# A change to a kernel

A Trainium2 kernel in raw Bass. Each change is traced through the code before it is run; then its result is given, and at the end why.

## The inputs

From the reference program:

~~~python
D_MODEL = 1024
BATCH = 1
SEQ = 2048
DEPTH = 1
ATTN_HEADS = 16
ATTN_KV_HEADS = 4
ATTN_HEAD_DIM = 64
ATTN_WIDTH = ATTN_HEADS * ATTN_HEAD_DIM
KV_WIDTH = ATTN_KV_HEADS * ATTN_HEAD_DIM
WINDOW = 128
ATTN_BLOCK = 128
ROPE_THETA = 10000.0
REC_HEADS = 8
REC_KEY_DIM = 128
REC_VAL_DIM = 128
REC_KEY_WIDTH = REC_HEADS * REC_KEY_DIM
REC_WIDTH = REC_HEADS * REC_VAL_DIM
REC_CHUNK = 64
EPS = 1e-6
D_MIX = ATTN_WIDTH + REC_WIDTH
IN_SPLITS = (ATTN_WIDTH, KV_WIDTH, KV_WIDTH, ATTN_WIDTH,
             REC_KEY_WIDTH, REC_KEY_WIDTH, REC_WIDTH, REC_WIDTH)
IN_WIDTH = sum(IN_SPLITS)
kernel_name = "hymba_swa_sink_hgrn2_adaln"
_drawn_inputs = setup_inputs
def setup_inputs(seed: int = 0) -> dict:
    key = jax.random.key(seed)
    ks = jax.random.split(key, 16)
    f32 = jnp.float32
    x = jax.random.normal(ks[0], (BATCH, SEQ, D_MODEL), f32)
    c = jax.random.normal(ks[1], (BATCH, D_MODEL), f32)
    positions = jnp.broadcast_to(jnp.arange(SEQ, dtype=jnp.int32), (BATCH, SEQ))
    norm_w = 1.0 + 0.02 * jax.random.normal(ks[2], (DEPTH, D_MODEL), f32)
    w_ada = jax.random.normal(ks[3], (DEPTH, D_MODEL, 3 * D_MODEL), f32) * D_MODEL ** -0.5
    b_ada = 0.02 * jax.random.normal(ks[4], (DEPTH, 3 * D_MODEL), f32)
    w_in = jax.random.normal(ks[5], (DEPTH, D_MODEL, IN_WIDTH), f32) * D_MODEL ** -0.5
    q_norm_w = 1.0 + 0.02 * jax.random.normal(ks[6], (DEPTH, ATTN_HEAD_DIM), f32)
    k_norm_w = 1.0 + 0.02 * jax.random.normal(ks[7], (DEPTH, ATTN_HEAD_DIM), f32)
    sinks = 0.5 * jax.random.normal(ks[8], (DEPTH, ATTN_HEADS), f32)
    rec_norm_w = 1.0 + 0.02 * jax.random.normal(ks[9], (DEPTH, REC_VAL_DIM), f32)
    lower_bounds = 0.1 * jax.random.normal(ks[10], (DEPTH + 1, REC_KEY_WIDTH), f32)
    w_out = jax.random.normal(ks[11], (DEPTH, D_MIX, D_MODEL), f32) * D_MIX ** -0.5
    return {"x": x, "c": c, "positions": positions, "norm_w": norm_w,
            "w_ada": w_ada, "b_ada": b_ada, "w_in": w_in, "q_norm_w": q_norm_w,
            "k_norm_w": k_norm_w, "sinks": sinks, "rec_norm_w": rec_norm_w,
            "lower_bounds": lower_bounds, "w_out": w_out}
def setup_inputs(seed=0):
    import zlib
    import numpy as np
    out = dict(_drawn_inputs(seed))
    spreads = {}
    factors = {'norm_w': 3.718, 'q_norm_w': 8.0, 'k_norm_w': 8.0, 'sinks': 200.0, 'rec_norm_w': 21.308}
    for name, (base, spread) in spreads.items():
        noise = np.random.default_rng([zlib.crc32(name.encode()), seed]).standard_normal(out[name].shape)
        drawn = base * np.exp(spread * noise) if base else spread * noise
        out[name] = __import__('jax').numpy.asarray(drawn.astype(out[name].dtype))
    for name, factor in factors.items():
        out[name] = (out[name] * factor).astype(out[name].dtype)
    return out
~~~

## The kernel

This version passes the check below. Parts that the changes do not touch are left out, as marked.

~~~python
from contextlib import ExitStack
import numpy as np
import concourse.bass as bass
from concourse import mybir
F32 = mybir.dt.float32
F32R = mybir.dt.float32r
I32 = mybir.dt.int32
ALU = mybir.AluOpType
ACT = mybir.ActivationFunctionType
AX_X = mybir.AxisListType.X
P = 128
D = 1024
KT = D // P
KH = KT // 2
SEQ = 2048
SEGS = 2
SEG = SEQ // SEGS
NBLK = SEG // P
HEADS, GROUPS, HD = 16, 4, 64
# ... lines 20 to 22 left out
RHEADS, RK = 8, 128
QUAD = 512
QUADS = SEG // QUAD
QB = QUAD // P
CH = 64
NCH = QUAD // CH
# ... lines 29 to 32 left out
HALF = 512
# ... lines 34 to 46 left out
GU = 2
GQ = KH * HALF
PRODS = 7
RING = 8
REC_T = RHEADS * QUADS
# ... lines 52 to 57 left out
AT_S = 2 * KT * SEG * 4
AT_RAW = AT_S + 3 * 2 * GQ * 4
AT_W = AT_RAW + 4 * GQ * 4
# ... lines 61 to 65 left out
def hybrid_layer(nc, x, cT, pos, norm_w, w_ada, b_cols, b_gate, w_in, qk_w, sinks, rec_w, lbT, w_out,
                 ident_d, masks_d, causal_d, freq_d, out, mixed_T, mixed, nat, x_T_d, a21_d, carry_k, carry_v):
    with ExitStack() as ctx:
        def sem(name):
            return ctx.enter_context(nc.semaphore(name))
        bank = [ctx.enter_context(nc.psum_tensor(f"bank{i}", [P, 512], F32)) for i in range(8)]
# ... lines 72 to 92 left out
        def place(at, name, shape, dt=F32):
            with ExitStack() as room:
                if at:
                    room.enter_context(nc.sbuf_tensor(f"{name}_below", [P, at // 4], F32))
                return room.enter_context(nc.sbuf_tensor(name, shape, dt))
        def row(at, *tensors):
            made = []
            for name, shape, dt in tensors:
                made.append(place(at, name, shape, dt))
                at += 4 * int(np.prod(shape[1:]))
            return made, at
        h_lo = place(0, "h_lo", [P, KT, SEG], F32R)
# ... lines 105 to 111 stand in the diff
            s_hi.append(place(at, f"s_hi{i}", [P, KH, QUAD], F32R))
            s_lo.append(place(at + GQ * 4, f"s_lo{i}", [P, KH, QUAD], F32R))
            s_f.append(place(at + GQ * 4, f"s_f{i}", [P, KH, QUAD]))
        B11, B12, B21, B22 = range(4)
        g_raw = [place(AT_RAW + q * GQ * 4, f"g_raw{q}", [P, KH, HALF]) for q in range(4)]
        g_hi, g_lo, g_t2 = [], [], []
        for i in range(2):
            at = AT_W + i * 2 * GQ * 4
# ... lines 120 to 127 stand in the diff
        w_hi = [place(AT_S, "w_hi0", [P, REG[0]], F32R), place(AT_S + 2 * 2 * GQ * 4, "w_hi1", [P, REG[1]], F32R)]
        w_lo = [place(AT_S + REG[0] * 4, "w_lo0", [P, REG[0]], F32R),
                place(AT_S + 2 * 2 * GQ * 4 + REG[1] * 4, "w_lo1", [P, REG[1]], F32R)]
        raw = [place(AT_RAW, "raw0", [P, REG[0]]), place(AT_RAW1, "raw1", [P, REG[1]])]
        rot = place(AT_ROT, "rot", [P, NBLK, 2, 2, HD])
        ang, turns, cosv, sinv = row(AT_RAW + REG[0] * 4, *((n, [P, NBLK, HD // 2], F32)
# ... lines 134 to 137 left out
        (wa_sum0, wa_sum1, c_bc, ones, diag_junk, mod_cols, b_col, norm_s, c_in, c_th, lb_in, lb_t), at = row(
            AT_W + 2 * GQ * 4, ("wa_sum0", [P, HALF], F32), ("wa_sum1", [P, HALF], F32), ("c_bc", [P, KT, P], F32),
            ("ones", [P, P], F32), ("diag_junk", [P, 4, P], F32), ("mod_cols", [P, 2 * KT], F32),
            ("b_col", [P, 2 * KT], F32), ("norm_s", [P, KT], F32), ("c_in", [P, KT], F32), ("c_th", [P, KT], F32),
            ("lb_in", [P, 2, RHEADS], F32), ("lb_t", [P, 4, RHEADS], F32))
# ... lines 143 to 158 left out
        made, at = row(AT_W, *sizes)
# ... lines 160 to 170 left out
        (chunk_keep, f_r, k_f, b_cum), at = row(AT_RAW + 2 * GQ * 4, *((n, [P, QUAD], F32) for n in
                                                                      ("chunk_keep", "f_r", "k_f", "b_cum")))
# ... lines 173 to 181 stand in the diff
            *((n, [P, QB, RK], F32) for n in ("a_T", "r_mix0", "r_mix1", "o_sq")))
        assert at <= AT_END - D * 4
        (xt0, xt1, o_ss, o_var, o_rinv), at = row(
            AT_ROT, ("xt0", [P, KH, P], F32), ("xt1", [P, KH, P], F32), ("o_ss", [P, 8], F32), ("o_var", [P, 8], F32),
            ("o_rinv", [P, 8], F32))
        (x_half, g_ones, ga_sum), at = row(at, ("x_half", [P, 8], F32), ("g_ones", [P, P], F32),
# ... lines 188 to 198 left out
        at = 2 * FT * D * 4
        (m_cols1, m_rows1, m_y), at = row(at, ("m_cols1", [P, ATT_F, P], F32), ("m_rows1", [P, RHEADS * RK], F32),
                                          ("m_y", [P, D], F32))
        assert at <= AT_W
        (m_cols0, m_rows0, m_hi0, m_hi1, m_lo0, m_lo1, xo0, xo1), at = row(
            AT_W, ("m_cols0", [P, ATT_F, P], F32), ("m_rows0", [P, RHEADS * RK], F32), ("m_hi0", [P, FT, P], F32R),
            ("m_hi1", [P, FT, P], F32R), ("m_lo0", [P, FT, P], F32R), ("m_lo1", [P, FT, P], F32R), ("xo0", [P, D], F32),
            ("xo1", [P, D], F32))
# ... lines 207 to 222 left out
        t1_ok, t2_ok, t3_ok, t4_ok = sem("t1_ok"), sem("t2_ok"), sem("t3_ok"), sem("t4_ok")
        xq_in = [sem(f"xq_in{q}") for q in range(3)]
        hmod_a, hmod_v = sem("hmod_a"), sem("hmod_v")
        hhi_ok, hop_ok = sem("hhi_ok"), sem("hop_ok")
        sums_ok = sem("sums_ok")
        a21_out, a21_in = sem("a21_out"), sem("a21_in")
        blk_ok = sem("blk_ok")
        p1_ok, comb_ok = sem("p1_ok"), sem("comb_ok")
        c11_ok = sem("c11_ok")
        nat_u2, nat_u3 = sem("nat_u2"), sem("nat_u3")
# ... lines 233 to 257 left out
        ak_ok, at_ok, knat_ok = sem("ak_ok"), sem("at_ok"), sem("knat_ok")
        u_ok, st_ok, o_ok = sem("u_ok"), sem("st_ok"), sem("o_ok")
# ... lines 260 to 279 left out
        def geq(eng, semaphore, v):
            if not isinstance(v, int) or v > 0:
                eng.wait_ge(semaphore, v)
# ... lines 283 to 300 left out
        def region(t, width):
            return t[:, 0:KT * width].rearrange("p (k n) -> p k n", k=KT)
# ... lines 303 to 309 stand in the diff
        X_STAGED = 16 * NBLK // 2
        def comb(n, kind, c):
            return 20 * n + kind[0] + kind[1] * c + 1
# ... lines 313 to 317 left out
        def w_use(s, r_index):
            return s * 8 + r_index
        block = ctx.enter_context(nc.Block())
        @block.sync
        def _(sp):
# ... lines 323 to 330 left out
            def load_quarter(n, q):
                at = ((n % GU) * 4 + q) * GQ
                sp.dma_start(g_raw[q][:].rearrange("p k n -> p (k n)"), w_in[:, at:at + GQ]).then_inc(raw_g[q], 16)
# ... lines 334 to 342 left out
            for dst, src in ((freq[:], freq_d), (pos_i[:], pos), (norm_s[:], norm_w), (b_col[:], b_cols),
                             (qk_wt[:], qk_w), (sink_bc[:], sinks), (rec_col[:], rec_w), (lb_in[:], lbT)):
                sp.dma_start(dst, src).then_inc(const_in, 16)
# ... lines 346 to 352 left out
            for dst, src in ((masks[:], masks_d), (causal[:], causal_d)):
                sp.dma_start(dst, src).then_inc(late_in, 16)
            def nat_out(tile, done, blk, h0):
                sp.dma_start(nat_b[blk, :, :, h0 * RK:(h0 + 2) * RK], tile[:].rearrange("p (a f) -> p a f", a=2)
                             ).then_inc(done, 16)
            def gemm_unit(s, u):
                n = s * GU + u
                b0, h0 = s * NBLK, 4 * u
                last = u == GU - 1
                if u == 0:
                    sp.wait_ge(hmod_a, s + 1)
                    sp.dma_start(a21_d[s], h_f[:, K1, T2]).then_inc(a21_out, 16)
# ... lines 365 to 368 left out
                if not last:
                    sp.wait_ge(wlo_ok, PRODS * n + 4)
                    load_quarter(n + 1, B11)
                    sp.wait_ge(wlo_ok, PRODS * n + 5)
                    load_quarter(n + 1, B12)
                else:
                    sp.wait_ge(wlo_ok, PRODS * n + 5)
                    load_att(0)
# ... lines 377 to 389 stand in the diff
                if not last:
                    sp.wait_ge(wlo_ok, PRODS * n + 7)
                    load_quarter(n + 1, B21)
                for c in range(4):
                    sp.wait_ge(comb_ok, comb(n, COMB_21, c))
                    nat_out(u3[c], nat_u3, b0 + 4 + c, h0)
            def gemm(s):
                for u in range(GU):
                    gemm_unit(s, u)
                done = (s + 1) * GU
                sp.wait_ge(nat_u2, 64 * done)
                sp.wait_ge(nat_u3, 128 * done)
                for c in range(3):
                    sp.wait_ge(nat_c[c], 16 * done * (2 if c == 0 else 1))
            def attention(s):
# ... lines 405 to 430 left out
                for r, fn in ((0, load_att), (1, load_att_b)):
                    sp.wait_ge(lo_ok[r], w_use(s, 0) * 2 + 2)
# ... lines 433 to 438 left out
                with sp.Fori(1, GROUPS - 1) as g:
                    for r, fn in ((0, load_att), (1, load_att_b)):
                        sp.wait_ge(lo_ok[r], g * 2 + (w_use(s, 0) * 2 + 2))
# ... lines 442 to 590 left out
        def _(pe):
# ... lines 592 to 611 left out
            def split_products(dst, pairs, first, last, **more):
                mm = None
                for m, (a, b) in enumerate(pairs):
                    mm = pe.matmul(dst, a, b, start=(first and m == 0), stop=(last and m == 2), **more)
                return mm
            def in_h(k0, t0):
                return lambda c, k: (h_hi[:, k0 + k, t0 + c * P:t0 + (c + 1) * P], h_lo[:, k0 + k, t0 + c * P:t0 + (c + 1) * P])
# ... lines 619 to 625 stand in the diff
                fresh = e not in (1, 5)
                if c == 0:
                    pe.wait_ge(wlo_ok, N + 1)
                    pe.wait_ge(hop_ok, (PRODS + 1) * s + e + 1)
                for k in range(KH):
                    ah, al = operand(c, k)
                    wh, wl = g_hi[N % 2][:, k, :], g_lo[N % 2][:, k, :]
                    mm = split_products(ring(n, at + c)[:, :], ((ah, wh), (ah, wl), (al, wh)), fresh and k == 0,
                                        k == KH - 1, skip_group_check=not fresh)
                mm.then_inc(blk_ok, 1)
# ... lines 636 to 642 stand in the diff
                    pe.wait_ge(x_ev_v, NBLK)
                elif s > 0:
                    done, count = ((fth_ok, 1), (qdec_ok, 1), (at_ok, QB), (knat_ok, 1))[c]
                    pe.wait_ge(done, count * s * REC_T)
                strassen(n, s, 0, c)
            def gemm_unit(s, u):
# ... lines 649 to 652 left out
                for c in range(4):
                    pe.wait_ge(p1_ok, 4 * n + c + 1)
                    strassen(n, s, 1, c)
                for c in range(4):
                    if u > 0:
                        pe.wait_ge(comb_ok, comb(n - 1, COMB_21, c))
# ... lines 659 to 664 left out
                for c in range(4):
                    pe.wait_ge(comb_ok, comb(n, COMB_U2, c))
                    strassen(n, s, 4, c)
                for c in range(4):
# ... lines 669 to 675 stand in the diff
                ah, al = h_hi[:, k, i * P:(i + 1) * P], h_lo[:, k, i * P:(i + 1) * P]
                return split_products(dst, ((ah, wh), (ah, wl), (al, wh)), k == 0, k == KT - 1)
            def project_cols(dst, r, c0, j, k):
                wh, wl = region(w_hi[r], 2 * RK)[:, k, c0:c0 + RK], region(w_lo[r], 2 * RK)[:, k, c0:c0 + RK]
                ah, al = h_hi[:, k, j * QUAD:(j + 1) * QUAD], h_lo[:, k, j * QUAD:(j + 1) * QUAD]
# ... lines 681 to 692 left out
            def project_f(s, h, j):
                r, use = unit_of(h)
                project(r, w_use(s, use), j == 0, lambda k: project_cols(bank[0][:, :], r, 0, j, k)).then_inc(rf_ok, 1)
            def project_q(s, h, j):
                r, use = unit_of(h)
                project(r, w_use(s, use), False, lambda k: project_cols(bank[1][:, :], r, RK, j, k)).then_inc(rq_ok, 1)
            def att_iter(s, g, i, first):
# ... lines 700 to 704 left out
                if head:
                    if first and i == NBLK // 2:
                        pe.wait_ge(hop_ok, (PRODS + 1) * (s + 1))
# ... lines 708 to 745 left out
                if one:
# ... lines 747 to 752 left out
                    for pair in range(0, GH, 2):
                        for m, (tq, tk) in enumerate(((qT_hi, kT_hi), (qT_hi, kT_lo), (qT_lo, kT_hi))):
                            for h in (pair, pair + 1):
                                lo = HD * (h % 2)
# ... lines 757 to 783 left out
            def outputs(T, t):
# ... lines 785 to 790 left out
                pe.wait_ge(st_ok, NCH * (T + 1))
# ... lines 792 to 797 left out
                mm.then_inc(o_ok, 1)
            def chunk_products(T, t):
# ... lines 800 to 809 left out
                mm.then_inc(ak_ok, 1)
            def chunk_states(s, T, t):
# ... lines 812 to 815 left out
                for c in range(NCH):
                    lo, q = CH * (c % 2), c // 2
# ... lines 818 to 820 left out
            def recurrence(s):
                for t in range(REC_T + 2):
# ... lines 823 to 839 left out
                    if t == REC_T and s + 1 < SEGS:
                        gemm_p1(s + 1, 0, 1)
                    if 1 <= t <= REC_T:
# ... lines 843 to 853 stand in the diff
                pe.wait_ge(comb_ok, 20 * GU * (s + 1))
                arrive(pe)
# ... lines 856 to 910 left out
        def _(act):
# ... lines 912 to 917 left out
            def copy_first(m):
                act.wait_ge(x_T, m + 1)
                act.activation(h_f[:, K1, tokens(m)], bank[2 + 2 * (m % 3)][:, :].rearrange("p (k t) -> p k t", k=KH),
                               ACT.Copy).then_inc(x_ev_a, 1)
# ... lines 922 to 928 left out
            act.activation(lb_t[:, 2:4, :], lb_t[:, 0:2, :], ACT.Exp).then_inc(pre_e, 1)
            def weights_hi(n, e):
# ... lines 931 to 948 stand in the diff
            def hi_a11(s):
                act.wait_ge(hmod_v, 3 * s + 1)
                hi(h_hi[:, K1, T1], a11_f[:])
            def hi_a12(s):
                act.wait_ge(hmod_v, 3 * s + 2)
                hi(h_hi[:, K2, T1], a12_f[:])
            def modulate_a21(s):
                if s > 0:
                    act.wait_ge(xq_in[2], 32)
                for k in range(KH):
# ... lines 959 to 979 stand in the diff
                    meet(act, next_phase(s - 1))
                for c in range(4):
# ... lines 982 to 989 stand in the diff
                    hi(s_hi[S4][:], s_f[S4][:])
                weights_hi(n, 5)
                if u == 0:
                    hi(h_hi[:, K2, T2], h_f[:, K2, T2])
                weights_hi(n, 6)
# ... lines 995 to 1005 stand in the diff
                size = size or REG[r]
                for half in (slice(0, size // 2), slice(size // 2, size)):
                    act.activation(w_hi[r][:, half], raw[r][:, half], ACT.Copy).then_inc(hi_ok[r], 1)
# ... lines 1009 to 1014 left out
            def att_iter(s, g, i, first):
# ... lines 1016 to 1028 left out
                if head:
# ... lines 1030 to 1036 left out
                    act.activation(vv[:, i + 1, :], bank[0][:, QW + HD:QKV], ACT.Copy).then_inc(v_read, 1)
                if one:
# ... lines 1039 to 1042 left out
                    act.activation(qT_hi[j % 2][:].rearrange("p a t -> p (a t)"), bank[4][:, 0:2 * P],
                                   ACT.Copy).then_inc(thi_ok, 1)
                    act.activation(kT_hi[:, j + 1, :], bank[4][:, 2 * P:3 * P], ACT.Copy).then_inc(thi_ok, 1)
# ... lines 1046 to 1060 left out
                if two:
# ... lines 1062 to 1065 left out
                    act.activation(pT[j % 2][:, 0:2, :, :].rearrange("p h a q -> p (h a q)"), bank[5][:, :],
                                   ACT.Copy).then_inc(pta_ok, 1)
# ... lines 1068 to 1079 left out
            def recurrence(s):
                for t in range(REC_T + 2):
# ... lines 1082 to 1094 left out
                    if t < REC_T:
                        act.wait_ge(rf_ok, T + 1)
                        geq(act, kout_ok, T)
                        geq(act, kinv_ok, T)
                        act.activation(k_f[:], bank[0][:, :], ACT.Tanh, scale=0.5).then_inc(fth_ok, 1)
                        act.wait_ge(fr_ok, T + 1)
                        act.activation(f_r[:], f_r[:], ACT.Ln, bias=head_par[:, h, 0:1]).then_inc(logf_ok, 1)
# ... lines 1102 to 1107 stand in the diff
                        act.wait_ge(rgs_ok, T if t <= REC_T else T - 1)
                        for q in range(QB):
# ... lines 1110 to 1119 left out
                    if s + 1 < SEGS:
                        if t in X_SQUARES:
                            geq(act, rgs_ok, T)
# ... lines 1123 to 1138 stand in the diff
                    gemm_unit(s, u)
                rotary_angles(s)
# ... lines 1141 to 1153 left out
            def m_rounded(n, b, first):
# ... lines 1155 to 1157 left out
                act.activation(m_hi[b][:, 0:ATT_F, :], m_cols[b][:], ACT.Copy).then_inc(mhi_ok, 1)
                for q in range(2):
                    act.wait_ge(mt_ok, n * 2 + (2 * b + q + 1))
                    at = ATT_F + 4 * q
                    act.activation(m_hi[b][:, at:at + 4, :].rearrange("p f t -> p (f t)"), bank[q][:, :],
                                   ACT.Copy).then_inc(mhi_ok, 1)
            for f in range(FT):
# ... lines 1165 to 1169 left out
                if f < ATT_F:
                    act.activation(wo_hi[:, f, :], wo_raw[:, f, :], ACT.Copy).then_inc(wohi_ok, 1)
# ... lines 1172 to 1178 left out
        def _(dve):
# ... lines 1180 to 1184 left out
            dve.scalar_tensor_tensor(c_act[:], c_th[:], 1.0, c_in[:], ALU.add, ALU.mult).then_inc(c_ready, 1)
# ... lines 1186 to 1206 left out
            dve.tensor_tensor(lb_t[:, 0:2, :], lb_in[:], lb_t[:, 2:3, :].to_broadcast([P, 2, RHEADS]),
                              ALU.subtract).then_inc(pre_v, 1)
            dve.tensor_copy(pos_f[:], pos_i[:]).then_inc(pre_v, 1)
            def mod_sum(t):
# ... lines 1211 to 1215 left out
                for k in range(1, KH):
                    dve.wait_ge(wa_sum_ok, KH * t + k)
                    dve.scalar_tensor_tensor(total, wa[t][:, k, :], c_act[:, k:k + 1], total,
                                             ALU.mult, ALU.add).then_inc(wa_sum_ok, 1)
# ... lines 1220 to 1229 left out
            dve.tensor_tensor(lb_t[:, 0, :], lb_t[:, 2, :], lb_t[:, 3, :], ALU.add).then_inc(pre_v, 1)
# ... lines 1231 to 1235 left out
            dve.tensor_scalar(head_par[:, :, 1], head_par[:, :, 0], -0.5, 0.5, ALU.mult, ALU.add).then_inc(pre_v, 1)
            dve.tensor_scalar(head_par[:, :, 2], head_par[:, :, 0], 0.5, -0.5, ALU.mult, ALU.add).then_inc(pre_v, 1)
# ... lines 1238 to 1247 left out
            dve.tensor_tensor(mod_b[:], mod_cols[:, 0:KT], b_col[:, 0:KT], ALU.add).then_inc(pre_v, 1)
            dve.tensor_tensor(mod_a[:], mod_cols[:, KT:2 * KT], b_col[:, KT:2 * KT], ALU.add).then_inc(pre_v, 1)
            dve.wait_ge(pre_v, 13)
# ... lines 1251 to 1258 stand in the diff
                dve.wait_ge(raw_g[B12], 16 * (n + 1))
# ... lines 1260 to 1266 stand in the diff
                dve.tensor_tensor(g_t2[N % 2][:], g_raw[B22][:], g_raw[B11][:], ALU.subtract).then_inc(t2_ok, 1)
            def weights_t3(n):
                dve.tensor_tensor(g_raw[B12][:], g_raw[B22][:], g_raw[B12][:], ALU.subtract).then_inc(t3_ok, 1)
            def weights_t4(n):
                dve.wait_ge(wlo_ok, PRODS * n + 2)
                dve.tensor_tensor(g_raw[B21][:], g_raw[B21][:], g_raw[B22][:], ALU.subtract).then_inc(t4_ok, 1)
                dve.wait_ge(t4_ok, 2 * n + 1)
                dve.tensor_tensor(g_raw[B21][:], g_raw[B21][:], g_raw[B11][:], ALU.add).then_inc(t4_ok, 1)
            def lo(dst, src, hi, at):
                dve.wait_ge(hhi_ok, at)
                dve.tensor_tensor(dst, src, hi.bitcast(F32), ALU.subtract).then_inc(hop_ok, 1)
# ... lines 1278 to 1291 left out
            def modulate_a22(s):
                if s > 0:
                    dve.wait_ge(xq_in[2], 32)
                modulate(lambda k: h_f[:, KH + k, T2], K2, T2)
            def lo_a11(s):
# ... lines 1297 to 1312 stand in the diff
                    half = slice(m * (size // 2), (m + 1) * (size // 2))
                    dve.wait_ge(hi_ok[r], w * 2 + (m + 1))
                    dve.tensor_tensor(w_lo[r][:, half], raw[r][:, half], w_hi[r][:, half].bitcast(F32),
                                      ALU.subtract).then_inc(lo_ok[r], 1)
            def gemm_unit(s, u):
                n, o0 = s * GU + u, s * (PRODS + 1)
# ... lines 1319 to 1348 stand in the diff
                    meet(dve, next_phase(s - 1))
                weights_lo(n, 5)
                for c in range(4):
# ... lines 1352 to 1376 stand in the diff
                for qk in range(2):
                    w1 = qk_wt[:, qk, 0:H2].unsqueeze(1).to_broadcast([P, NBLK, H2])
# ... lines 1379 to 1383 left out
            def att_iter(s, g, i, first):
# ... lines 1385 to 1389 left out
                if two:
                    j = (i - 2) % NBLK
                    waits = [(s_ok, n + (i - 1))]
                    if past >= 3:
                        waits.append((max_ok, n * 2 + 2 * (i - 2)))
                    if past >= 4:
                        waits.append((pt_ok, n + (i - 3)))
# ... lines 1397 to 1421 left out
                if two:
                    j = (i - 2) % NBLK
                    dve.wait_ge(exp_ok, n * (GH + 1) + (GH + 1) * (i - 1))
                    dve.tensor_tensor(den2, den[j % 2], sink_e[j % 2], ALU.add).then_inc(rden_ok, 1)
# ... lines 1426 to 1469 left out
            def gate_piece(t):
# ... lines 1471 to 1473 left out
                for k in range(KH):
# ... lines 1475 to 1477 left out
                    else:
                        dve.wait_ge(ga_ok, KH * t + k)
                        dve.scalar_tensor_tensor(ga_sum[:], wg[t % 2][:, k, :], c_act[:, kt:kt + 1], ga_sum[:],
                                                 ALU.mult, ALU.add).then_inc(ga_ok, 1)
            def gate_half(t):
# ... lines 1483 to 1485 left out
                dve.tensor_tensor(at, bank[6][:, :], at, ALU.add).then_inc(ga_done, 1)
            def carry_states(s, T, t):
                h, j, b = t // QUADS, t % QUADS, t % 2
                dve.wait_ge(u_ok, T + 1)
                for c in range(NCH):
                    src = state[:, h, :] if j == 0 and c == 0 else s_in[b][:, c, :]
# ... lines 1492 to 1502 left out
                    dve.scalar_tensor_tensor(dst, src, e_b[b][:, c * CH + CH - 1:c * CH + CH],
                                             bank[4 + c % 2][:, (c // 2) * P:(c // 2 + 1) * P],
                                             ALU.mult, ALU.add).then_inc(st_ok, 1)
            def recurrence(s):
# ... lines 1507 to 1510 left out
                if s + 1 == SEGS:
                    dve.memset(g_ones[:], 1.0)
                for t in range(REC_T + 2):
# ... lines 1514 to 1519 stand in the diff
                        dve.scalar_tensor_tensor(rg, o_sq[:].rearrange("p b f -> p (b f)"), 1.0, rg, ALU.add, ALU.mult
# ... lines 1521 to 1529 left out
                    if t < REC_T:
                        dve.wait_ge(fth_ok, T + 1)
                        geq(dve, bcum_ok, T)
                        dve.tensor_scalar(f_r[:], k_f[:], 1.0, head_par[:, h, 1:2], ALU.add, ALU.mult).then_inc(fr_ok, 1)
# ... lines 1534 to 1536 left out
                    if 1 <= t <= REC_T:
                        waits_alone(dve, (ak_ok, T), (o_ok, T - 1))
                        for q in range(QB):
                            dve.copy_predicated(a_T[:, q, :], causal[:], bank[2][:, tokens(q)]).then_inc(at_ok, 1)
                    if t < REC_T:
# ... lines 1542 to 1544 left out
                        dve.tensor_tensor_scan(b_cum[:], chunk_keep[:], f_r[:], 0.0, ALU.mult, ALU.add).then_inc(bcum_ok, 1)
# ... lines 1546 to 1562 left out
                    if t < REC_T:
                        dve.wait_ge(eb_ok, T + 1)
                        dve.wait_ge(rq_ok, T + 1)
                        geq(dve, o_ok, T - 1)
                        dve.tensor_tensor(q_dec[b][:], bank[1][:, :], e_b[b][:], ALU.mult).then_inc(qdec_ok, 1)
                    for half in x_halves(s, t)[1:]:
# ... lines 1569 to 1576 stand in the diff
            dve.wait_ge(x_ev_a, NBLK)
            dve.wait_ge(x_ev_v, NBLK)
            modulate_a11(0)
# ... lines 1580 to 1586 stand in the diff
                    gemm_unit(s, u)
                rotary_tables(s)
# ... lines 1589 to 1608 left out
            def m_rest(n, b):
                dve.wait_ge(mhi_ok, n * 3 + (3 * b + 1))
                dve.tensor_tensor(m_lo[b][:, 0:ATT_F, :], m_cols[b][:], m_hi[b][:, 0:ATT_F, :].bitcast(F32),
                                  ALU.subtract).then_inc(mlo_ok, 1)
                for q in range(2):
                    at = ATT_F + 4 * q
                    dve.wait_ge(mhi_ok, n * 3 + (3 * b + q + 2))
                    dve.tensor_tensor(m_lo[b][:, at:at + 4, :].rearrange("p f t -> p (f t)"), bank[q][:, :],
                                      m_hi[b][:, at:at + 4, :].rearrange("p f t -> p (f t)").bitcast(F32),
                                      ALU.subtract).then_inc(mlo_ok, 1)
            def finish_rows(n, b, first):
# ... lines 1620 to 1627 left out
                for c in range(2):
                    dve.wait_ge(ygate_ok, n * 2 + (2 * b + c + 1))
                    dve.tensor_tensor(xo[b][:, c * HALF:(c + 1) * HALF], xo[b][:, c * HALF:(c + 1) * HALF], y_tmp[c],
                                      ALU.add).then_inc(yout_ok, 1)
# ... lines 1632 to 1770 left out
    return np.eye(P, dtype=np.float32), masks, causal, sign
# ... lines 1772 to 1821 left out
~~~

## The check

Each version is built for the chip and then run in the instruction-level simulator with its race detector on. The run must end, and the outputs must be finite and agree with the reference within bounds. A version can fail by a data race, a semaphore race, a deadlock, NaN or inf, wrong values, a read of memory that it has not written, or a refusal by the build. The simulator fills memory that was never written with NaN and refuses most reads of bytes that still belong to an earlier tile. The race detector takes semaphore waits and drains, with what follows from them, as order. Queue order serves between TensorE's matmuls and transposes, except in the row-tile case below; on another engine it does not order a compute instruction's write after an earlier compute instruction's read, whatever the distance. It also counts as data races, when nothing orders them, two engines on one PSUM bank and 32-partition quadrant, reads included; two matmuls from different row tiles of one tiling mode into one bank and quadrant; and two Pool instructions in which different Q7 cores both read or both write the same 16 partitions, the cores being counted from each operand's start partition. A wait on an engine's compute instruction covers its earlier compute instructions. Most reads of SBUF or PSUM bytes last written under another tensor's name are refused, padding included.

## Change 1, to the kernel above

~~~diff
--- before.py
+++ after.py
@@ -105,7 +105,7 @@
         h_hi = place(KT * SEG * 4, "h_hi", [P, KT, SEG], F32R)
         h_f = place(0, "h_f", [P, KT, SEG])
         x_first = [place(KT * SEG * 4 + m * D * 4, f"x_first{m}", [P, KT, P]) for m in range(NBLK)]
-        S2, S1, S4 = range(3)
+        S4, S1, S2 = range(3)
         s_hi, s_lo, s_f = [], [], []
         for i in range(3):
             at = AT_S + i * 2 * GQ * 4
@@ -120,8 +120,8 @@
             g_hi.append(place(at, f"g_hi{i}", [P, KH, HALF], F32R))
             g_lo.append(place(at + GQ * 4, f"g_lo{i}", [P, KH, HALF], F32R))
             g_t2.append(place(at + GQ * 4, f"g_t2_{i}", [P, KH, HALF]))
-        a11_f = place(AT_S + GQ * 4, "a11_f", [P, KH, QUAD])
-        a12_f = place(AT_S, "a12_f", [P, KH, QUAD])
+        a11_f = place(AT_S, "a11_f", [P, KH, QUAD])
+        a12_f = place(AT_S + GQ * 4, "a12_f", [P, KH, QUAD])
         u2 = [place(AT_U + c * HALF * 4, f"u2_{c}", [P, HALF]) for c in range(4)]
         u3 = [place(AT_U + (4 + c) * HALF * 4, f"u3_{c}", [P, HALF]) for c in range(4)]
         c22 = [place(AT_C + c * HALF * 4, f"c22_{c}", [P, HALF]) for c in range(3)]
@@ -173,9 +173,9 @@
         assert at <= AT_RAW1
         (r_v0, r_v1, rg_w0, rg_w1), at = row(AT_RAW + GQ * 4, *((n, [P, QB, RK], F32) for n in
                                                                ("r_v0", "r_v1", "rg_w0", "rg_w1")))
-        (s_in0, s_in1, e_b0, e_b1, q_dec0, q_dec1), at = row(
-            AT_W + 2 * GQ * 4, ("s_in0", [P, NCH, RK], F32), ("s_in1", [P, NCH, RK], F32), ("e_b0", [P, QUAD], F32),
-            ("e_b1", [P, QUAD], F32), ("q_dec0", [P, QUAD], F32), ("q_dec1", [P, QUAD], F32))
+        (s_in0, e_b0, q_dec0, s_in1, e_b1, q_dec1), at = row(
+            AT_W + 2 * GQ * 4, ("s_in0", [P, NCH, RK], F32), ("e_b0", [P, QUAD], F32), ("q_dec0", [P, QUAD], F32),
+            ("s_in1", [P, NCH, RK], F32), ("e_b1", [P, QUAD], F32), ("q_dec1", [P, QUAD], F32))
         assert at <= AT_U
         (k_inv0, k_inv1, k_out0, k_out1, k_nat, a_T, r_mix0, r_mix1, o_sq), at = row(
             AT_U, *((n, [P, QUAD], F32) for n in ("k_inv0", "k_inv1", "k_out0", "k_out1", "k_nat")),
@@ -303,7 +303,7 @@
         T1, T2 = slice(0, QUAD), slice(QUAD, SEG)
         K1, K2 = slice(0, KH), slice(KH, KT)
         def ring(n, at):
-            return bank[(n * 20 + at) % RING]
+            return bank[(n * 4 + at) % RING]
         def unit_of(h):
             return h % 2, 4 + h // 2
         COMB_U2, COMB_U3, COMB_22, COMB_12, COMB_21 = (0, 1), (4, 2), (5, 2), (12, 1), (16, 1)
@@ -377,13 +377,14 @@
                 for c in range(4):
                     sp.wait_ge(comb_ok, comb(n, COMB_22, c))
                     nat_out(c22[c % 3], nat_c[c % 3], b0 + 4 + c, h0 + 2)
+                if last:
+                    sp.wait_ge(blk_ok, 4 * (PRODS * n + 5))
+                    sp.dma_start(h_f[:, K1, T2], a21_d[s]).then_inc(a21_in, 16)
                 sp.wait_ge(wlo_ok, PRODS * n + 6)
                 if not last:
                     load_quarter(n + 1, B22)
                 else:
                     load_att_b(0)
-                    sp.wait_ge(blk_ok, 4 * (PRODS * n + 5))
-                    sp.dma_start(h_f[:, K1, T2], a21_d[s]).then_inc(a21_in, 16)
                 for c in range(4):
                     sp.wait_ge(comb_ok, comb(n, COMB_12, c))
                     nat_out(u2[c], nat_u2, b0 + c, h0 + 2)
@@ -619,7 +620,7 @@
             def in_s(i):
                 return lambda c, k: (s_hi[i][:, k, tokens(c)], s_lo[i][:, k, tokens(c)])
             A11, A12, A21, A22 = in_h(0, 0), in_h(KH, 0), in_h(0, QUAD), in_h(KH, QUAD)
-            PRODUCTS = ((0, A11), (0, A12), (4, in_s(S2)), (8, in_s(S1)), (12, A21), (8, in_s(S4)), (16, A22))
+            PRODUCTS = ((0, A11), (0, A12), (4, in_s(S1)), (0, in_s(S2)), (0, A21), (4, in_s(S4)), (0, A22))
             def strassen(n, s, e, c):
                 N = PRODS * n + e
                 at, operand = PRODUCTS[e]
@@ -636,7 +637,7 @@
             def gemm_p1(s, u, c):
                 n = s * GU + u
                 if u > 0:
-                    pe.wait_ge(comb_ok, comb(n - 1, COMB_U3, c))
+                    pe.wait_ge(comb_ok, comb(n - 1, COMB_12, c))
                 elif s == 0 and c == 0:
                     pe.wait_ge(mod_used, MOD_H)
                     pe.wait_ge(x_ev_a, NBLK)
@@ -669,7 +670,7 @@
                     pe.wait_ge(comb_ok, comb(n, COMB_22, c))
                     strassen(n, s, 5, c)
                 for c in range(4):
-                    pe.wait_ge(comb_ok, comb(n, COMB_12, c))
+                    pe.wait_ge(comb_ok, comb(n, COMB_U3, c))
                     strassen(n, s, 6, c)
             def project_rows(dst, r, i, c0, c1, width, k):
                 wh, wl = region(w_hi[r], width)[:, k, c0:c1], region(w_lo[r], width)[:, k, c0:c1]
@@ -843,11 +844,8 @@
                         chunk_states(s, T - 1, t - 1)
                     for half in x_halves(s, t)[1:]:
                         transpose_half(half)
-                    if s + 1 < SEGS and t == REC_T - 1:
-                        gemm_p1(s + 1, 0, 0)
-                    if s + 1 < SEGS and t == REC_T:
-                        gemm_p1(s + 1, 0, 2)
-                        gemm_p1(s + 1, 0, 3)
+                    if s + 1 < SEGS and t >= REC_T - 1:
+                        gemm_p1(s + 1, 0, (0, 2, 3)[t - (REC_T - 1)])
             for s in range(SEGS):
                 for u in range(GU):
                     gemm_unit(s, u)
@@ -931,18 +929,18 @@
                 N = PRODS * n + e
                 if N >= 2:
                     act.wait_ge(blk_ok, 4 * (N - 1))
-                q = (B11, B21, None, B11, B12, B22, B21)[e]
+                q = (B11, B21, B11, None, B12, B22, B21)[e]
                 if e in (0, 1, 5):
                     act.wait_ge(raw_g[q], 16 * (n + 1))
                 if e == 2:
+                    act.wait_ge(t1_ok, n + 1)
+                if e == 3:
                     act.wait_ge(t2_ok, n + 1)
-                if e == 3:
-                    act.wait_ge(t1_ok, n + 1)
                 if e == 4:
                     act.wait_ge(t3_ok, n + 1)
                 if e == 6:
                     act.wait_ge(t4_ok, 2 * n + 2)
-                src = g_t2[N % 2] if e == 2 else g_raw[q]
+                src = g_t2[N % 2] if e == 3 else g_raw[q]
                 act.activation(g_hi[N % 2][:], src[:], ACT.Copy).then_inc(whi_ok, 1)
             def hi(dst, src):
                 act.activation(dst, src, ACT.Copy).then_inc(hhi_ok, 1)
@@ -959,21 +957,20 @@
                     a = act.activation(h_f[:, k, T2], h_f[:, k, T2], ACT.Identity, bias=mod_b[:, k:k + 1],
                                        scale=mod_a[:, k:k + 1])
                 a.then_inc(hmod_a, 1)
+            def copy_p1(s, n, c):
+                act.wait_ge(blk_ok, 4 * PRODS * n + c + 1)
+                geq(act, nat_u2, 64 * n)
+                geq(act, ak_ok, s * REC_T)
+                act.activation(u2[c][:], ring(n, c)[:, :], ACT.Copy).then_inc(p1_ok, 1)
             def gemm_unit(s, u):
                 n = s * GU + u
-                for c in range(4):
-                    act.wait_ge(blk_ok, 4 * PRODS * n + c + 1)
-                    geq(act, nat_u2, 64 * n)
-                    if s > 0 and u == 0:
-                        act.wait_ge(ak_ok, s * REC_T)
-                    act.activation(u2[c][:], ring(n, c)[:, :], ACT.Copy).then_inc(p1_ok, 1)
-                    if c == 0:
-                        if s > 0 and u == 0:
-                            act.wait_ge(o_ok, s * REC_T)
-                        weights_hi(n, 1)
+                if s == 0 or u > 0:
+                    for c in range(4):
+                        copy_p1(s, n, c)
+                        if c == 0:
+                            weights_hi(n, 1)
                 if u == 0:
-                    act.wait_ge(sums_ok, 4 * s + 4)
-                    hi(s_hi[S2][:], s_f[S2][:])
+                    act.wait_ge(sums_ok, 4 * s + 1)
                     hi(s_hi[S1][:], s_f[S1][:])
                 weights_hi(n, 2)
                 if s > 0 and u == 0:
@@ -982,8 +979,12 @@
                     act.wait_ge(blk_ok, 4 * (PRODS * n + 1) + c + 1)
                     geq(act, nat_u3, 128 * n)
                     act.activation(u3[c][:], ring(n, c)[:, :], ACT.Copy).then_inc(c11_ok, 1)
+                    if u == 0 and c == 2:
+                        act.wait_ge(sums_ok, 4 * s + 2)
+                        hi(s_hi[S2][:], s_f[S2][:])
                 weights_hi(n, 3)
                 if u == 0:
+                    act.wait_ge(sums_ok, 4 * s + 4)
                     hi(h_hi[:, K1, T2], h_f[:, K1, T2])
                 weights_hi(n, 4)
                 if u == 0:
@@ -995,11 +996,10 @@
                 if u + 1 < GU:
                     weights_hi(n + 1, 0)
                 else:
-                    act.wait_ge(blk_ok, 4 * (PRODS * n + 4))
-                    split_hi(0, w_use(s, 0))
                     act.wait_ge(a21_in, 16 * (s + 1))
                     hi(h_hi[:, K1, T2], h_f[:, K1, T2])
                     act.wait_ge(blk_ok, 4 * (PRODS * n + 6))
+                    split_hi(0, w_use(s, 0))
                     split_hi(1, w_use(s, 0))
             def split_hi(r, w, size=None):
                 act.wait_ge(raw_in[r], w * 16 + 16)
@@ -1102,6 +1102,14 @@
                     if 1 <= t <= REC_T:
                         act.wait_ge(ak_ok, T)
                         act.activation(k_nat[:], bank[3][:, :], ACT.Copy).then_inc(knat_ok, 1)
+                    if s + 1 < SEGS and t == REC_T:
+                        hi_a12(s + 1)
+                        modulate_a21(s + 1)
+                    if s + 1 < SEGS and t == REC_T + 1:
+                        act.wait_ge(o_ok, T - 2)
+                        weights_hi(GU * (s + 1), 1)
+                        for c in range(3):
+                            copy_p1(s + 1, GU * (s + 1), c)
                     if t >= 2:
                         act.wait_ge(o_ok, T - 1)
                         geq(act, orinv_ok, 2 * (T - 2))
@@ -1123,16 +1131,14 @@
                             square_half(X_SQUARES[t], QB * (T - 1))
                         if t == REC_T - 1:
                             hi_a11(s + 1)
-                        if t == REC_T:
-                            hi_a12(s + 1)
                         if t == REC_T + 1:
-                            modulate_a21(s + 1)
+                            copy_p1(s + 1, GU * (s + 1), 3)
             act.wait_ge(pre_v, 14)
             act.wait_ge(x_ev_a, NBLK)
             act.wait_ge(x_T, NBLK)
-            modulate_a21(0)
             weights_hi(0, 0)
             hi_a11(0)
+            modulate_a21(0)
             hi_a12(0)
             for s in range(SEGS):
                 for u in range(GU):
@@ -1251,8 +1257,8 @@
             dve.scalar_tensor_tensor(mod_a[:], mod_a[:], 1.0, norm_s[:], ALU.add, ALU.mult).then_inc(pre_v, 1)
             def weights_lo(n, e):
                 N = PRODS * n + e
-                q = (B11, B21, None, B11, B12, B22, B21)[e]
-                src = g_t2[N % 2] if e == 2 else g_raw[q]
+                q = (B11, B21, B11, None, B12, B22, B21)[e]
+                src = g_t2[N % 2] if e == 3 else g_raw[q]
                 dve.wait_ge(whi_ok, N + 1)
                 dve.tensor_tensor(g_lo[N % 2][:], src[:], g_hi[N % 2][:].bitcast(F32), ALU.subtract).then_inc(wlo_ok, 1)
             def weights_t1(n):
@@ -1260,7 +1266,7 @@
                 dve.wait_ge(wlo_ok, PRODS * n + 1)
                 dve.tensor_tensor(g_raw[B11][:], g_raw[B12][:], g_raw[B11][:], ALU.subtract).then_inc(t1_ok, 1)
             def weights_t2(n):
-                N = PRODS * n + 2
+                N = PRODS * n + 3
                 dve.wait_ge(blk_ok, 4 * (N - 1))
                 dve.wait_ge(t1_ok, n + 1)
                 dve.wait_ge(raw_g[B22], 16 * (n + 1))
@@ -1297,16 +1303,17 @@
                 lo(h_lo[:, K1, T1], a11_f[:], h_hi[:, K1, T1], s * (PRODS + 1) + 1)
             def lo_a12(s):
                 lo(h_lo[:, K2, T1], a12_f[:], h_hi[:, K2, T1], s * (PRODS + 1) + 2)
-            def gemm_sums(s):
+            def gemm_s1(s):
                 dve.wait_ge(hmod_a, s + 1)
                 dve.wait_ge(hmod_v, 3 * s + 3)
                 dve.tensor_tensor(s_f[S1][:], h_f[:, K1, T2], h_f[:, K2, T2], ALU.add).then_inc(sums_ok, 1)
+            def gemm_sums(s):
+                dve.wait_ge(sums_ok, 4 * s + 1)
+                dve.tensor_tensor(s_f[S2][:], s_f[S1][:], a11_f[:], ALU.subtract).then_inc(sums_ok, 1)
+                dve.wait_ge(sums_ok, 4 * s + 2)
+                dve.tensor_tensor(s_f[S4][:], a12_f[:], s_f[S2][:], ALU.subtract).then_inc(sums_ok, 1)
                 dve.wait_ge(a21_out, 16 * (s + 1))
                 dve.tensor_tensor(h_f[:, K1, T2], a11_f[:], h_f[:, K1, T2], ALU.subtract).then_inc(sums_ok, 1)
-                dve.wait_ge(sums_ok, 4 * s + 2)
-                dve.tensor_tensor(s_f[S2][:], s_f[S1][:], a11_f[:], ALU.subtract).then_inc(sums_ok, 1)
-                dve.wait_ge(sums_ok, 4 * s + 3)
-                dve.tensor_tensor(s_f[S4][:], a12_f[:], s_f[S2][:], ALU.subtract).then_inc(sums_ok, 1)
             def split_lo(r, w, size=None):
                 size = size or REG[r]
                 for m in range(2):
@@ -1319,30 +1326,34 @@
                 N0 = PRODS * n
                 def done(e, c):
                     dve.wait_ge(blk_ok, 4 * (N0 + e) + c + 1)
+                def add_u2(c):
+                    done(3, c)
+                    dve.tensor_tensor(u2[c][:], ring(n, c)[:, :], u2[c][:], ALU.add).then_inc(comb_ok, 1)
+                if s == 0 or u > 0:
+                    weights_lo(n, 1)
+                if s == 0 and u == 0:
+                    modulate_a22(0)
                 if u == 0:
-                    if s == 0:
-                        weights_lo(n, 1)
+                    gemm_s1(s)
+                weights_t1(n)
+                if u == 0:
+                    lo(s_lo[S1][:], s_f[S1][:], s_hi[S1][:], o0 + 3)
+                weights_lo(n, 2)
+                if u == 0:
                     gemm_sums(s)
-                    if s > 0:
-                        weights_lo(n, 1)
-                else:
-                    weights_lo(n, 1)
-                weights_t1(n)
                 weights_t2(n)
                 if u == 0:
-                    lo(s_lo[S2][:], s_f[S2][:], s_hi[S2][:], o0 + 3)
-                weights_lo(n, 2)
-                if u == 0:
-                    lo(s_lo[S1][:], s_f[S1][:], s_hi[S1][:], o0 + 4)
+                    lo(s_lo[S2][:], s_f[S2][:], s_hi[S2][:], o0 + 4)
+                weights_lo(n, 3)
                 weights_t3(n)
-                weights_lo(n, 3)
-                for c in range(4):
-                    done(2, c)
-                    dve.tensor_tensor(u2[c][:], ring(n, 4 + c)[:, :], u2[c][:], ALU.add).then_inc(comb_ok, 1)
                 if u == 0:
                     lo(h_lo[:, K1, T2], h_f[:, K1, T2], h_hi[:, K1, T2], o0 + 5)
                 weights_lo(n, 4)
+                add_u2(0)
+                add_u2(1)
                 weights_t4(n)
+                add_u2(2)
+                add_u2(3)
                 if u == 0:
                     lo(s_lo[S4][:], s_f[S4][:], s_hi[S4][:], o0 + 6)
                 if s > 0 and u == 0:
@@ -1352,25 +1363,25 @@
                     done(4, c)
                     dve.wait_ge(comb_ok, comb(n, COMB_U2, c))
                     dve.wait_ge(nat_u3, 128 * n + 64)
-                    dve.tensor_tensor(u3[c][:], ring(n, 12 + c)[:, :], u2[c][:], ALU.add).then_inc(comb_ok, 1)
+                    dve.tensor_tensor(u3[c][:], ring(n, c)[:, :], u2[c][:], ALU.add).then_inc(comb_ok, 1)
                     dve.wait_ge(comb_ok, comb(n, COMB_U3, c))
                     geq(dve, nat_c[c % 3], (32 * n if c == 0 else 32 * n + 16) if c % 3 == 0 else 16 * n)
-                    dve.tensor_tensor(c22[c % 3][:], ring(n, 8 + c)[:, :], u3[c][:], ALU.add).then_inc(comb_ok, 1)
+                    dve.tensor_tensor(c22[c % 3][:], ring(n, 4 + c)[:, :], u3[c][:], ALU.add).then_inc(comb_ok, 1)
                 if u == 0:
                     lo(h_lo[:, K2, T2], h_f[:, K2, T2], h_hi[:, K2, T2], o0 + 7)
                 weights_lo(n, 6)
                 for c in range(4):
                     done(5, c)
-                    dve.tensor_tensor(u2[c][:], ring(n, 8 + c)[:, :], u2[c][:], ALU.add).then_inc(comb_ok, 1)
+                    dve.tensor_tensor(u2[c][:], ring(n, 4 + c)[:, :], u2[c][:], ALU.add).then_inc(comb_ok, 1)
                 if u + 1 < GU:
                     weights_lo(n + 1, 0)
                 else:
+                    lo(h_lo[:, K1, T2], h_f[:, K1, T2], h_hi[:, K1, T2], o0 + 8)
                     split_lo(0, w_use(s, 0))
-                    lo(h_lo[:, K1, T2], h_f[:, K1, T2], h_hi[:, K1, T2], o0 + 8)
                     split_lo(1, w_use(s, 0))
                 for c in range(4):
                     done(6, c)
-                    dve.tensor_tensor(u3[c][:], ring(n, 16 + c)[:, :], u3[c][:], ALU.add).then_inc(comb_ok, 1)
+                    dve.tensor_tensor(u3[c][:], ring(n, c)[:, :], u3[c][:], ALU.add).then_inc(comb_ok, 1)
             def rotary_tables(s):
                 dve.wait_ge(trig_a, s * 3 + 3)
                 H2 = HD // 2
@@ -1514,6 +1525,10 @@
                     T, h, j, b = s * REC_T + t, t // QUADS, t % QUADS, t % 2
                     if t >= 2:
                         carry_states(s, T - 2, t - 2)
+                    if s + 1 < SEGS and t == REC_T + 1:
+                        lo_a12(s + 1)
+                        dve.wait_ge(o_ok, T - 1)
+                        weights_lo(GU * (s + 1), 1)
                     if 1 <= t <= REC_T:
                         rg = rg_w[1 - b][:].rearrange("p b f -> p (b f)")
                         dve.wait_ge(rgth_ok, T)
@@ -1569,8 +1584,6 @@
                         copy_half(half)
                     if s + 1 < SEGS and t == REC_T - 1:
                         lo_a11(s + 1)
-                    if s + 1 < SEGS and t == REC_T:
-                        lo_a12(s + 1)
                     if s + 1 < SEGS and t == REC_T + 1:
                         modulate_a22(s + 1)
             dve.wait_ge(pre_v, 14)
@@ -1580,7 +1593,6 @@
             weights_lo(0, 0)
             lo_a11(0)
             modulate_a12(0)
-            modulate_a22(0)
             lo_a12(0)
             for s in range(SEGS):
                 for u in range(GU):
~~~

### Trace

1. The hunks, in order.
 - S slots: `S4, S1, S2 = range(3)`, so S4 takes slot 0 and S2 slot 2.
 - `a11_f` moves to AT_S and `a12_f` to AT_S+GQ*4.
 - Recurrence row: `s_in`, `e_b`, `q_dec` are reordered by parity.
 - `ring` becomes `(n * 4 + at) % RING`.
 - SP: the a21 reload moves before the `load_att_b(0)` wait.
 - PE: PRODUCTS is reordered (e=2 is S1 at 4, e=3 is S2 at 0, e=4 at 0, e=5 at 4, e=6 at 0). The waits in `gemm_p1` and before e=6 change, and so does the p1 placement in `recurrence`.
 - ACT: weight sources for e=2 and e=3 swap. `copy_p1` is factored out. The S1 and S2 roundings are split, with waits `sums_ok` 4s+1 and 4s+2. The tail splits and the recurrence placements move.
 - DVE: `weights_lo` and `weights_t2` indices change. `gemm_sums` is split into `gemm_s1` and the rest. `gemm_unit` is reordered, and ring offsets and preamble order change.

2. Row reorder. The six tensors keep their shapes and total, so the end address is unchanged. `e_b[b]` and `q_dec[b]` are still selected by name. The swap moves which parity sits at which address; the total gives no space question.

3. Banks. With n=0, at 0 gives banks 0-3 and at 4 gives banks 4-7. With n=1 they swap. Products e=0 and e=1 accumulate at 0, e=2 and e=5 at 4, and e=3, e=4, e=6 reuse 0.
 Does e=6 overwrite e=4 too early? PE waits `comb(n, COMB_U3, c)`, and that increment comes from the DVE add that reads `ring(n, c)`. Closed.
 Does the next unit's e=0 hit unread e=5 banks? At n=1, offset 0 is banks 4-7, last read by the COMB_12 adds, and `gemm_p1` waits `comb(n - 1, COMB_12, c)`. That line orders it.

4. Algebra and weights. B11 becomes T1 = B12-B11, `g_t2` = B22-T1, B12 becomes B22-B12. With e=2 reading B11 after `t1_ok` and e=3 reading `g_t2` after `t2_ok`, the pairs are S1·T1 and S2·T2. N for `weights_t2` is now 7n+3, and the buffer `g_t2[N % 2]` was last used by e=1, covered by `blk_ok` 4*(7n+2). The pairing is right.

5. hhi and hop counts for s=0. ACT rounds a11 (1), a12 (2), S1 (3), S2 (4), the K1,T2 difference (5), S4 (6), K2,T2 (7), reloaded a21 (8). The DVE `lo` calls wait o0+3 for S1, o0+4 for S2 and so on, in the same order. PE waits `hop_ok` e+1. The counts agree.

6. Slot 0 overlays. `a12_f` occupies the bytes of `s_f[S4]`; S4 = a12_f - S2 is an aligned in-place operation. `a11_f` occupies `s_hi[S4]`; ACT writes that after its wait `sums_ok` 4s+4, past the last read of `a11_f`. `lo_a12` reads `a12_f` earlier on DVE, and the wait `sums_ok` 4s+1 on the later `gemm_s1` covers it. No fault here.

7. Slot 1 overlay. The two lines are `s_lo.append(place(at + GQ * 4, f"s_lo{i}", ...))` and `s_f.append(place(at + GQ * 4, f"s_f{i}", ...))`. So `s_f[S1]` and `s_lo[S1]`, both i=1, are the same bytes at AT_S + 3*GQ*4. Who reads `s_f[S1]`, and when? `gemm_s1` writes it, ACT's `hi(s_hi[S1][:], s_f[S1][:])` reads it, `lo(S1)` reads it, and `gemm_sums` reads it in `s_f[S1][:], a11_f[:], ALU.subtract`.

8. DVE order for n=0, s=0, u=0: `weights_lo(0,1)`, `modulate_a22(0)`, `gemm_s1(0)` (sums_ok 1), `weights_t1(0)`, then `lo(s_lo[S1][:], s_f[S1][:], s_hi[S1][:], 3)`, `weights_lo(0,2)`, and only then `gemm_sums(0)`.
 The `lo` replaces the S1 bytes with the small residual S1 - s_hi[S1], under the name s_lo1. `gemm_sums` then reads the same bytes as s_f1. Nothing rewrites s_f1 in between: `weights_lo(0,2)` writes only `g_lo[0]`. Before the change all four sums ran ahead of all three S-slot `lo` calls, so the overlay was safe.

9. Is this point reached? `gemm_s1` needs `hmod_a` 1 from `modulate_a21(0)`, which ACT issues in its preamble, and `hmod_v` 3, whose last source `modulate_a22(0)` precedes it on DVE. `lo(S1)` waits `hhi_ok` 3. ACT reaches `hi(S1)` after four `copy_p1` calls and `weights_hi(0,1)`, whose `blk_ok` values 1 to 4 come from e=0, which depends on neither sum. `weights_hi(0,2)` waits `t1_ok` 1, already issued by DVE. Then `gemm_sums` waits `sums_ok` 1, already met. No cycle stands in front, so the read occurs in the first unit.

10. Is the pair also unordered? The read waits on `sums_ok` 1, which precedes `lo(S1)`, and on no `hop_ok` 3. The intervening `whi_ok` wait follows ACT work that does not wait on `hop_ok`. The Trainium skill's Vector page says the drain does not make a same-engine read after write safe, though one intervening operation removed the measured staleness. So an unordered pair exists at the same instruction too. Even with a perfect wait the bytes would belong to s_lo1.

11. Another place on DVE: S4 reads `s_f[S2]`, then `lo(S2)` writes the same bytes. `lo(S2)` waits `hhi_ok` 4, and that rounding waits only `sums_ok` 4s+2, before S4 (4s+3). `weights_t2` waits on `blk_ok`, an older `t1_ok` and a load. No line covers the S4 read, so a write after a read on the Vector queue is left open. It comes later than step 8.

12. SP: the a21 reload waits `blk_ok` 4*(7n+5), so e=4 has read its operands, and ACT's last rounding waits `a21_in`. Lines 365-368 are left out, and nothing is drawn from them.

13. Weighing. The first fault met is the S2 subtraction in `gemm_sums(0)`, which reads `s_f[S1]` after `lo(S1)` has filled those bytes as `s_lo[S1]`. It happens on every schedule and in the first unit. A refusal of a read of another tensor's bytes is the forecast. The missing order at the same read makes a data race the next likeliest report, and wrong values would follow if neither spoke.

Verdict before the run: it reads memory that it has not written, or goes out of bounds (chance of passing: 3 in 100).

### Result

The version failed with a data race.

~~~text
RaceCondition: Single-core race (core 0)
READ(s_f1) without proper synchronization with prior op WRITE(s_lo1) which is DVE instruction #106, but this READ is only synchronized with DVE instructions through #105.
Prior Instruction I-11693 : DVE TensorTensor wait:S[hhi_ok]>=3 out=[dt.float32r@s_lo1_set:[[2048, 128], [1, 2048]]] in=[dt.float32@s_f1_set:[[2048, 128], [1, 2048]], dt.float32@s_hi1_set:[[2048, 128], [1, 2048]]] op=AluOpType.subtract  update:S[hop_ok]++1
Current Instruction I-11697 : DVE TensorTensor wait:S[sums_ok]>=1 out=[dt.float32@s_f2_set:[[2048, 128], [1, 2048]]] in=[dt.float32@s_f1_set:[[2048, 128], [1, 2048]], dt.float32@a11_f_set:[[2048, 128], [1, 2048]]] op=AluOpType.subtract  update:S[sums_ok]++1
~~~

## Trying a fix

Steps 7 and 8 found this fault. I-11693 is `lo` of S1, waiting `hhi_ok` 3; I-11697 is the S2 subtraction in `gemm_sums(0)`, waiting only `sums_ok` 1, so DVE #106 is uncovered. Step 11's open S4 read before `lo` of S2 needs `sums_ok` 4s+3 as well.

~~~diff
--- before.py
+++ after.py
@@ -1313,4 +1313,5 @@
                 dve.wait_ge(sums_ok, 4 * s + 2)
                 dve.tensor_tensor(s_f[S4][:], a12_f[:], s_f[S2][:], ALU.subtract).then_inc(sums_ok, 1)
+                dve.wait_ge(sums_ok, 4 * s + 3)
                 dve.wait_ge(a21_out, 16 * (s + 1))
                 dve.tensor_tensor(h_f[:, K1, T2], a11_f[:], h_f[:, K1, T2], ALU.subtract).then_inc(sums_ok, 1)
@@ -1338,8 +1339,7 @@
                 weights_t1(n)
                 if u == 0:
+                    gemm_sums(s)
                     lo(s_lo[S1][:], s_f[S1][:], s_hi[S1][:], o0 + 3)
                 weights_lo(n, 2)
-                if u == 0:
-                    gemm_sums(s)
                 weights_t2(n)
                 if u == 0:
~~~

S2 now reads `s_f[S1]` while it still holds the sum, and the wait for `sums_ok` 4s+2 before S4 orders that read ahead of `lo` of S1. The new wait for 4s+3 orders the S4 read ahead of `lo` of S2. No count or address moves. `a21_out` follows `hmod_a`, so no cycle appears. The remaining risk is a hidden second fault where the second segment's early `modulate_a21` and `weights_hi` wait on left-out loads. Chance of passing: 66 in 100.

The patched version passed the check.

The run confirms that the patched version passes in the simulator; it was not run on a chip. The patch cures the fault: S2 again reads S1 before the residual replaces it. It gives up part of the overlap, since `lo` of S1 now also follows S4 and the difference, with its `a21_out` wait, where only S2 had to precede it. The added `sums_ok` 4s+3 wait closes step 11's pair by rule, but no run tested either hunk alone.

## Why change 1 failed

The deciding rule is the check's: a read must be synchronized with the prior write to its bytes. Order alone would not be enough here, since S2 also needs the value from before that write. In the first kernel the sums preceded both residuals, and ACT rounded S2 and S1 only after `sums_ok` 4s+4.

A chip would be harmed: by the code's own order S2 is computed from the residual instead of S1, and a wait alone would not restore S1 (not run).

The trace in hindsight. Steps 7 to 10 reached the cause; step 13 went wrong. It put "A refusal of a read of another tensor's bytes" first, although step 10 had recorded "So an unordered pair exists at the same instruction too". It assumed, without support, that the name check speaks before the race detector.

Step 6 holds: the wait `sums_ok` 4s+1 stands in `gemm_sums`, `gemm_s1` makes the increment after `lo_a12`, and so the wait covers `lo_a12`.

Step 11 left the S4 read against the `lo(S2)` write open. The patched version orders them with the wait for `sums_ok` 4s+3. The failing run stopped at the earlier read.

To carry over. When sums and residuals that share bytes are reordered, list every reader that still needs the old value, and check that it comes before the overwrite in the code and that a wait orders the two. If an unordered overwrite and a read under the old name meet at one instruction, do not assume the name check reports before the race detector.
